# A change to a kernel

A Trainium2 kernel in raw Bass. Each change is traced through the code before it is run; then its result is given, and at the end why.

## The inputs

From the reference program:

~~~python
D_MODEL = 1024
BATCH = 1
SEQ = 128
DEPTH = 2
DEC_BATCH = 1
DEC_SEQ = 512
PAST_LEN = 128
GRID_W = 64
HEAD_DIM = 64
Q_BLOCK = 128
EPS = 1e-6
ROPE_THETA = 10000.0
MIX_WIDTH = D_MODEL
N_EVEN = (DEPTH + 1) // 2
N_ODD = DEPTH // 2
POOL_WINDOWS = (2, 4, 8, 16)
POOL_GROUPS = len(POOL_WINDOWS)
POOL_WIDTH = MIX_WIDTH // 4
POOL_GW = POOL_WIDTH // POOL_GROUPS
B_HEADS = (MIX_WIDTH - POOL_WIDTH) // HEAD_DIM
B_KV = B_HEADS // 3
EVEN_SIZES = (POOL_WIDTH, B_HEADS * HEAD_DIM, B_KV * HEAD_DIM, B_KV * HEAD_DIM)
C_HEADS = MIX_WIDTH // 2 // HEAD_DIM
C_KV = C_HEADS // 4
C_WINDOW = 128
D_HEADS = MIX_WIDTH // 2 // HEAD_DIM
NA_ROWS = 8
NA_COLS = 16
ODD_SIZES = (C_HEADS * HEAD_DIM, C_KV * HEAD_DIM, C_KV * HEAD_DIM,
             D_HEADS * HEAD_DIM, D_HEADS * HEAD_DIM, D_HEADS * HEAD_DIM)
D_FF = 2816
CONV_W = 3
kernel_name = 'hybrid_diffusion_prefix_trunk_step'
~~~

The reference program's inputs, by name, type and shape:

~~~text
x_prompt: float32 [1, 128, 1024]
x_sample: float32 [1, 512, 1024]
cache_b_k: float32 [1, 1, 128, 4, 64]
cache_b_v: float32 [1, 1, 128, 4, 64]
cache_c_k: float32 [1, 1, 128, 2, 64]
cache_c_v: float32 [1, 1, 128, 2, 64]
cache_d_k: float32 [1, 1, 128, 8, 64]
cache_d_v: float32 [1, 1, 128, 8, 64]
c: float32 [1, 1024]
c_ctx: float32 [1024]
w_mod: float32 [2, 1024, 6144]
b_mod: float32 [2, 6144]
g_mix_pre: float32 [2, 1024]
g_mix_post: float32 [2, 1024]
g_ffn_pre: float32 [2, 1024]
g_ffn_post: float32 [2, 1024]
w_in_even: float32 [1, 1024, 1536]
w_pool: float32 [1, 4, 64, 64]
pool_scale: float32 [1, 256]
g_q_b: float32 [1, 64]
g_k_b: float32 [1, 64]
w_in_odd: float32 [1, 1024, 2304]
sink_c: float32 [1, 8]
rpb_d: float32 [1, 8, 15, 31]
w_mix_out: float32 [2, 1024, 1024]
w_ffn_in: float32 [2, 1024, 5632]
w_ffn_conv: float32 [2, 3, 5632]
w_ffn_out: float32 [2, 2816, 1024]
~~~

## The kernel

This version passes the check below. Parts that the changes do not touch are left out, as marked.

~~~python
from contextlib import ExitStack
import concourse.bass as bass
from concourse import mybir
from concourse.alu_op_type import AluOpType as ALU
F32 = mybir.dt.float32
F32R = mybir.dt.float32r
ACT = mybir.ActivationFunctionType
AX = mybir.AxisListType
P = 128
D = 1024
KD = D // P
NS = 512
NP = 128
NT = NS + NP
HT = NT // 2
DH = 64
SCALE = DH ** -0.5
EPS = 1e-6
FH = 11
# ... lines 20 to 26 left out
SLOT = FH * P
CTX0, PR0 = NS, NS + NP
POOL_STEPS = 18
# ... lines 30 to 41 stand in the diff
    def __init__(self, kind, step):
        self.kind, self.pair, self.half = kind, step // JOBS, step % 2
        self.t = step % JOBS // 2
        self.prompt = self.t == 4
        near = (max(self.t - 1, 0), min(self.t + 1, 3)) if kind == "C" else (0, 3)
        self.tiles = [] if self.prompt else list(range(near[0], near[1] + 1))
        self.lo = NS - P * len(self.tiles)
        self.scaled = kind == "C" or (kind == "D" and not self.prompt)
        self.split = kind != "C" and not self.prompt
        self.q0 = P * self.t
        self.vctx = 5 if self.prompt else 4
        self.kctx = PR0 if self.prompt else CTX0
        self.latent = 8 * self.pair + min(step % JOBS, 8)
    def head_col(self, it):
        if self.kind == "B":
            return DH * it + DH * (6 * self.pair + 3 * self.half)
        if self.kind == "C":
            return DH * 2 * it + DH * (self.pair + 4 * self.half)
        return 4 * DH * it + (512 + DH * (2 * self.pair + self.half))
    def v_col(self, it):
        if self.kind == "B":
            return 0 * it + P * self.pair + DH * self.half
        if self.kind == "C":
            return DH * self.half
# ... lines 66 to 71 stand in the diff
    with ExitStack() as ctx:
        place = [16512]
        def at(name, shape, dt, byte):
            return nc.alloc_sbuf_tensor_at(name, shape, dt, offset=byte)
        def sb(name, shape, dt=F32):
            n = 4
            for s in shape[1:]:
                n *= s
            t = at(name, shape, dt, place[0])
            place[0] += (n + 31) // 32 * 32
            return t
        def sem(name):
            return ctx.enter_context(nc.semaphore(name))
# ... lines 85 to 87 left out
        whi = sb("whi", [P, 2, SLOT], F32R)
        wlo = sb("wlo", [P, 2, SLOT], F32R)
# ... lines 90 to 101 left out
        onesd = sb("onesd", [P, P])
        onesh = sb("onesh", [P, P])
        wpool = sb("wpool", [P, 2, P])
        wconv = sb("wconv", [P, 88, 3])
        cvec = sb("cvec", [P, 2 * KD])
# ... lines 107 to 112 stand in the diff
        coef = sb("coef", [P, 2, 2, 4, KD])
        small = sb("small", [P, 2 + 2 + 8])
        pscale = small[:, 0:2]
        gqk = small[:, 2:4]
        sink = small[:, 4:12]
        stat8 = sb("stat8", [P, 7, 2])
# ... lines 119 to 134 left out
        mh = over("mh", [P, 2, 1024], F32R)
        ml = over("ml", [P, 2, 1024], F32R)
# ... lines 137 to 140 left out
        osb = y[:, :, :].rearrange("p k n -> p (k n)").rearrange("p (t d) -> p t d", t=5)
        yf = y[:, :, :].rearrange("p k n -> p (k n)")
        def ring(base, n, width, where=work):
# ... lines 144 to 154 left out
        apad = ring(0, 2, AW)
        ptmp = ring(2 * AW, 2, AW)
        pfo = [work[:, i * AW:i * AW + NT] for i in range(2)]
# ... lines 158 to 164 stand in the diff
        fsh = yf[:, 2560:3072]
        ft1 = yf[:, 3072:3584]
        ft2 = yf[:, 3584:4096]
        fqn = yf[:, 4096:4608]
        ps = ctx.enter_context(nc.psum_tensor("ps", [P, 8, 512], F32))
        psf = ps[:, :, :].rearrange("p b n -> p (b n)")
        bankA = [ps[:, 0, 0:HT], ps[:, 2, 0:HT]]
        bankB = [ps[:, 1, 0:HT], ps[:, 3, 0:HT]]
# ... lines 173 to 178 stand in the diff
        s_unit = sem("unit_multiplied")
        s_fa = sem("first_half_read")
        s_fb = sem("second_half_read")
        s_const = sem("constants_loaded")
# ... lines 183 to 191 left out
        s_mhi = sem("mod_weights_hi")
        s_mlo = sem("mod_weights_lo")
        s_mod = sem("mod_multiplied")
        s_mblk = sem("mod_block_done")
        s_mrow = sem("mod_rows_copied")
        s_mt = sem("mod_rows_turned")
        s_modb = sem("mod_biased")
        s_coef = sem("coefficients_ready")
# ... lines 200 to 228 left out
        s_ptb = sem("turned_ctx_copied")
        s_o = sem("values_summed")
        s_den = sem("denominator_ready")
        s_rinv = sem("inverse_denominator")
        s_oe = sem("attention_out_ready")
# ... lines 234 to 251 left out
        CONSTS = [("cos", cos[:, :]), ("sin", sin[:, :]), ("maskc", maskc[:, :]), ("maskd", maskd[:, :]),
# ... lines 253 to 255 left out
        n_const = len(CONSTS)
# ... lines 257 to 260 left out
        def scores_of(job, s):
            if job.split:
                return ps[:, 2 * s:2 * s + 2, 0:HT]
            return psf[:, 1024 * s + job.lo:1024 * s + NT]
        def mod_col(layer, part, stream):
# ... lines 266 to 299 stand in the diff
            sp.wait_ge(s_out, 16 * 4)
            sp.wait_ge(s_outx, 16)
        @block.scalar
        def _(act):
            def hi(s, kk, pair):
                act.wait_ge(s_raw[s], 16 * pair + 16)
                act.wait_ge(s_unit, 2 * pair + (s + 1))
                nc.scalar.activation(whi[:, s, 0:kk * P], raw[:, s, 0:kk * P], ACT.Copy).then_inc(s_hi, 1)
            def pairs(phase, evac, skip_first=0):
                u0, n = UNITS[phase]
                nxt = PHASES.index(phase) + 1
                kk = kchunks(phase)
                knext = kchunks(PHASES[nxt]) if nxt < len(PHASES) else None
                def body(h, k2):
                    for s in range(2):
                        act.wait_ge(s_unit, 2 * h + (u0 + s + 3))
# ... lines 316 to 319 left out
            def run(phase, evac):
                body, n, kk, knext = pairs(phase, evac)
# ... lines 322 to 328 left out
            def copy_a(dst, s):
                nc.scalar.activation(dst, bankA[s], ACT.Copy).then_inc(s_fa, 1)
            def square(k, n, src, s):
                act.wait_ge(s_stat, k + (8 * n + 1))
                act.nop(nofuse=True)
                nc.scalar.activation(sq[s], src, ACT.Square).then_inc(s_sq, 1)
# ... lines 335 to 340 left out
            def pre_norm(layer, which):
                n = norm_index(layer, which)
# ... lines 343 to 348 stand in the diff
                        act.wait_ge(s_hl, 2 * h + (hidx + s + 1))
                        for st, f, t in SEG:
                            last = nc.scalar.activation(
                                hf[s][:, f:t], tn[s][:, f:t], ACT.Identity,
                                scale=coef[:, layer, st, which, bass.ds(2 * h + s, 1)],
                                bias=mod_col(layer, part, st)[:, bass.ds(2 * h + s, 1)])
                        last.then_inc(s_tu, 1)
# ... lines 356 to 365 left out
            for name, dst in CONSTS:
                act.dma_start(dst, a[name]).then_inc(s_const, 16)
            act.dma_start(qk[:, 6:8, CTX0:PR0], a["kctx0"]).then_inc(s_ctx, 16)
            act.dma_start(v[:, 4, 0:2 * P], a["vctx0"]).then_inc(s_ctx, 16)
            act.wait_ge(s_cvec, 16)
            nc.scalar.activation(csilu[:, :], cvec[:, :], ACT.Silu).then_inc(s_csilu, 1)
# ... lines 372 to 390 stand in the diff
                    act.wait_ge(s_unit, 2 * pair + (s + 3))
                    hi(s, k2, pair + 1)
                    copy_a(dsts[s], s)
            def value_pair(pair, col):
                act.wait_ge(s_unit, 2 * pair + 4)
                for s in range(2):
                    hi(s, KD, pair + 1)
                nc.scalar.activation(v[:, 0:2, bass.ds(col, 2 * P)], ps[:, 0, :], ACT.Copy).then_inc(s_fa, 2)
# ... lines 399 to 403 left out
            with act.Fori(0, 4) as h:
                for s in range(2):
                    c = 2 * h + s
                    act.wait_ge(s_fa, c + 5)
                    act.wait_ge(s_fb, c + 5)
# ... lines 409 to 416 left out
            def attention(kind):
                g0, its, _ = GROUPS[kind]
                nj, jb = 2 * JOBS, JOBS * g0
                with act.Fori(0, its) as it:
                    for step in range(nj + 1):
                        if step < nj:
                            job = Job(kind, step)
                            jv = nj * it + (jb + step)
                            s = step % 2
                            act.wait_ge(s_neg, jv + 1)
                            act.wait_ge(s_pt, jv + 1)
                            act.wait_ge(s_rinv, jv + 1)
                            if kind == "C":
                                act.nop(nofuse=True)
                                nc.scalar.activation(stat8[:, 2, s:s + 1], sink[:, bass.ds(2 * it + (job.pair + 4 * job.half), 1)], ACT.Exp,
                                                     bias=stat8[:, 1, s:s + 1]).then_inc(s_es, 1)
                            dst = pb[:, s, job.lo:NT]
                            src, sc = (dst, 1.0) if job.scaled else (scores_of(job, s), SCALE)
                            if job.split:
                                dst = dst.rearrange("p (b n) -> p b n", b=2)
                                src = src if not job.scaled else dst
                            nc.scalar.activation(dst, src, ACT.Exp, bias=stat8[:, 1, s:s + 1],
                                                 scale=sc, accum_out=stat8[:, 3, s:s + 1]).then_inc(s_p, 1)
                        if step >= 1:
                            job = Job(kind, step - 1)
                            jv = nj * it + (jb + step - 1)
                            if not job.prompt:
                                act.wait_ge(s_pt, jv + 3)
# ... lines 445 to 450 stand in the diff
                    e = first_event + c
                    s = c % 2
# ... lines 453 to 462 left out
            def y_phase(phase, norm, copies, squares):
                u0, n = UNITS[phase]
                def f(h, s, u):
                    if copies:
                        copy_a(part(y, 2 * h + s, 0, HT), s)
                    if squares:
                        act.wait_ge(s_fa, u + 3)
                        act.wait_ge(s_fb, u + 3)
                        square(2 * h + s, norm, chunk(y, 2 * h + s), s)
                run(phase, f)
            def ffn_half(layer, half):
                phase = (layer, f"fin{half}")
                u0 = UNITS[phase][0]
# ... lines 476 to 527 left out
        def _(dve):
            V = nc.vector
            def lo(s, kk, u):
                dve.wait_ge(s_hi, u + 1)
                V.tensor_tensor(wlo[:, s, 0:kk * P], raw[:, s, 0:kk * P], whi[:, s, 0:kk * P].bitcast(F32),
                                ALU.subtract).then_inc(s_lo, 1)
            def run(phase, evac):
                u0, n = UNITS[phase]
                nxt = PHASES.index(phase) + 1
                kk = kchunks(phase)
# ... lines 538 to 550 left out
            def copy_b(dsts, s):
                f = 0
                for dst in dsts:
                    n = HT if len(dsts) == 1 else (NS - HT, NP)[f > 0]
                    last = V.tensor_copy(dst, bankB[s][:, f:f + n])
                    f += n
                last.then_inc(s_fb, 1)
            def unit_pair(pair, dsts, k2=KD):
                for s in range(2):
                    dve.wait_ge(s_unit, 2 * pair + (s + 3))
# ... lines 561 to 567 left out
            def pre_norm(layer, which):
# ... lines 569 to 571 left out
                with dve.Fori(0, KD // 2) as h:
                    for s in range(2):
                        dve.wait_ge(s_hh, 2 * h + (hidx + s + 1))
                        V.tensor_tensor(chunk(hl, 2 * h + s), hf[s], chunk(hh, 2 * h + s).bitcast(F32),
                                        ALU.subtract).then_inc(s_hl, 1)
# ... lines 577 to 582 stand in the diff
                        for st, f, t in SEG:
                            xs = part(x, 2 * h + s, f, t - f)
                            last = V.scalar_tensor_tensor(
                                out=xs, in0=tn[s][:, f:t], scalar=coef[:, layer, st, which, bass.ds(2 * h + s, 1)],
                                in1=xs, op0=ALU.mult, op1=ALU.add)
                        last.then_inc(s_tu, 1)
# ... lines 589 to 616 stand in the diff
                V.tensor_copy(v[:, 2:4, bass.ds(col, 2 * P)], ps[:, 1, :].rearrange("p (t n) -> p t n", t=2))
                V.tensor_copy(v[:, 5, bass.ds(col, 2 * P)], ps[:, 2, 0:2 * P]).then_inc(s_fb, 2)
                for s in range(2):
                    lo(s, KD, 2 * pair + (s + 2))
# ... lines 621 to 625 left out
            def head_norm(c, g):
# ... lines 627 to 631 left out
                V.scalar_tensor_tensor(out=fqn, in0=part(qk, c, 0, NS), scalar=g, in1=frec[:, 0:NS], op0=ALU.mult,
                                       op1=ALU.mult).then_inc(s_fn, 1)
                V.scalar_tensor_tensor(out=pr, in0=pr, scalar=g, in1=frec[:, NS:NT], op0=ALU.mult,
                                       op1=ALU.mult).then_inc(s_fn, 1)
# ... lines 636 to 651 left out
            def attention(kind):
                g0, its, _ = GROUPS[kind]
                nj, jb = 2 * JOBS, JOBS * g0
                with dve.Fori(0, its) as it:
                    for step in range(nj + 2):
                        if step < nj:
                            job = Job(kind, step)
                            s = step % 2
                            jv = nj * it + (jb + step)
# ... lines 661 to 667 left out
                            if kind == "C":
# ... lines 669 to 672 left out
                                dve.wait_ge(s_ss, nj * it + (step + 1))
                                V.tensor_reduce(stat8[:, 0, s:s + 1], sbuf, AX.X,
                                                ALU.max).then_inc(s_mx, 1)
                                dve.wait_ge(s_mx, jv + 1)
                                V.tensor_scalar(negm, stat8[:, 0, s:s + 1],
                                                sink[:, bass.ds(2 * it + (job.pair + 4 * job.half), 1)], -1.0,
                                                ALU.max, ALU.mult).then_inc(s_neg, 1)
                            else:
                                if job.scaled:
# ... lines 682 to 688 left out
                                    V.tensor_scalar(pb[:, s, NS:NT], ps[:, 2 * s + 1, NS - HT:HT], SCALE, None,
                                                    ALU.mult).then_inc(s_ss, 1)
                                    dve.wait_ge(s_ss, 16 * it + (40 + job.latent + 1))
                                    scores = sbuf
                                V.tensor_reduce(stat8[:, 0, s:s + 1], scores, AX.XY if job.split and not job.scaled
                                                else AX.X, ALU.max).then_inc(s_mx, 1)
                                dve.wait_ge(s_mx, jv + 1)
                                V.tensor_scalar(negm, stat8[:, 0, s:s + 1], -1.0 if job.scaled else -SCALE, None,
                                                ALU.mult).then_inc(s_neg, 1)
                        if 1 <= step <= nj:
                            job = Job(kind, step - 1)
                            s = (step - 1) % 2
                            jv = nj * it + (jb + step - 1)
                            dve.wait_ge(s_p, jv + 3)
                            dve.wait_ge(s_oe, jv + 1)
                            total = stat8[:, 3, s:s + 1]
                            if kind == "C":
                                V.tensor_tensor(stat8[:, 4, s:s + 1], total, stat8[:, 2, s:s + 1],
                                                ALU.add).then_inc(s_den, 1)
                                dve.wait_ge(s_den, nj * it + step)
                                total = stat8[:, 4, s:s + 1]
                            V.reciprocal(stat8[:, 5, s:s + 1], total).then_inc(s_rinv, 1)
                            dve.wait_ge(s_pt, jv + 3)
                            dve.wait_ge(s_o, jv + 1)
                            V.tensor_copy(pts[:, s, NS:NT], ps[:, 5, 0:NP]).then_inc(s_ptb, 1)
                        if step >= 2:
                            job = Job(kind, step - 2)
                            s = step % 2
                            jv = nj * it + (jb + step - 2)
                            dve.wait_ge(s_o, jv + 3)
# ... lines 719 to 724 stand in the diff
                    s = c % 2
                    dve.wait_ge(s_oth, oth0 + 2 * c + 2)
# ... lines 727 to 729 left out
                                    ALU.subtract).then_inc(s_otl, 1)
            for c in range(2):
# ... lines 732 to 737 stand in the diff
                    dve.wait_ge(s_fa, u0 + 2)
                    dve.wait_ge(s_fb, u0 + 2)
                def f(h, s, u, split):
                    if add:
                        ya = part(y, 2 * h + s, 0, HT)
                        yb = part(y, 2 * h + s, HT, HT)
                        V.tensor_tensor(ya, bankA[s], ya, ALU.add).then_inc(s_fa, 1)
                        V.tensor_tensor(yb, bankB[s], yb, ALU.add).then_inc(s_fb, 1)
# ... lines 746 to 792 left out
            dve.wait_ge(s_unit, 2 * p1 + 12 + 3)
            copy_b((qk[:, 12, HT:NS], qk[:, 12, PR0:PR0 + NP]), 0)
            lo(0, KD, 2 * p1 + 14)
            dve.wait_ge(s_unit, 2 * p1 + 13 + 3)
            V.tensor_copy(v[:, 5, 0:P], context[1]).then_inc(s_fb, 1)
# ... lines 798 to 804 stand in the diff
                dve.wait_ge(s_fro, r + 1)
                V.tensor_copy(fqn, part(qk, c, 0, NS)).then_inc(s_fn, 2)
                rope(c, r)
            with dve.Fori(0, 4) as c:
                rope_plain(c, c + 8)
            rope_plain(12, 12)
# ... lines 811 to 816 stand in the diff
            ffn(1)
            post_norm(1, 3)
        @block.gpsimd
        def _(pool):
            G = nc.gpsimd
            def scale_rows(n, src):
                pool.wait_ge(s_rec, n + 1)
                with pool.Fori(0, KD // 2) as h:
                    for s in range(2):
                        pool.wait_ge(s_tu, 2 * h + (8 * n + s + 1))
                        G.tensor_tensor(tn[s], chunk(src, 2 * h + s), rec, ALU.mult).then_inc(s_t, 1)
            def rope_sin(n, r0):
                with pool.Fori(r0, r0 + n) as r:
                    pool.wait_ge(s_fsh, r + 1)
                    G.tensor_tensor(ft1, fsh, sin[:, :], ALU.mult).then_inc(s_ft1, 1)
            def clear_q(n):
                for q in (qh, ql):
                    G.memset(q[DH:P, :, 0, :].bitcast(F32), 0.0).then_inc(s_qzero, 1)
                    G.memset(q[0:DH, :, 1, :].bitcast(F32), 0.0).then_inc(s_qzero, 1)
# ... lines 836 to 841 left out
            def stage(kind, it, i):
                g0, _, st0 = GROUPS[kind]
# ... lines 844 to 914 left out
            pool.wait_ge(s_unit, UNITS[(1, "in")][0] + 2)
# ... lines 916 to 920 left out
            def mask_bias(e, n):
                pool.wait_ge(s_eload[e], 16 * n)
                r = erow[e].rearrange("p (r c) -> p r c", c=64)
# ... lines 924 to 933 stand in the diff
            pool.wait_ge(s_ctx1, 32)
            pool.dma_start(o["k1"], qk[:, 8:13, PR0:PR0 + NP]).then_inc(s_out, 16)
# ... lines 936 to 960 left out
        def _(pe):
            T = nc.tensor
# ... lines 963 to 967 left out
            def unit(s, u, kk, hi, lo):
# ... lines 969 to 971 left out
                for k in range(kk):
                    for n, (w, h) in enumerate(((whi, hi), (whi, lo), (wlo, hi))):
                        st, sp_ = k == 0 and n == 0, k == kk - 1 and n == 2
                        T.matmul(bankA[s], slot(w, s, k), h[:, k, 0:HT], start=st, stop=sp_)
                        last = T.matmul(bankB[s], slot(w, s, k), h[:, k, HT:NT], start=st, stop=sp_)
                last.then_inc(s_unit, 1)
            def unit_v(s, u):
# ... lines 979 to 981 left out
                for t in range(5):
                    out = latent[s][:, t * P:(t + 1) * P] if t < 4 else context[s]
                    for k in range(KD):
                        for n, (w, h) in enumerate(((whi, hh), (whi, hl), (wlo, hh))):
                            last = T.matmul(out, h[:, k, t * P:(t + 1) * P], slot(w, s, k),
                                            start=k == 0 and n == 0, stop=k == KD - 1 and n == 2)
                last.then_inc(s_unit, 1)
            def pair_v(u):
                pe.wait_ge(s_lo, u + 2)
                pe.wait_ge(s_fa, u + 2)
                pe.wait_ge(s_fb, u + 2)
                for t in range(5):
                    out = ps[:, t // 2, t % 2 * 2 * P:(t % 2 + 1) * 2 * P].rearrange("p (a n) -> p a n", a=2)
                    for k in range(KD):
                        for n, (w, h) in enumerate(((whi, hh), (whi, hl), (wlo, hh))):
                            last = T.matmul(out, h[:, k, t * P:(t + 1) * P], w[:, :, k * P:(k + 1) * P],
                                            start=k == 0 and n == 0, stop=k == KD - 1 and n == 2)
                last.then_inc(s_unit, 2)
            def dense(s, u):
                unit(s, u, KD, hh, hl)
            def stat(n, k, s):
                first, last = (k == 0, k == KD - 1) if isinstance(k, int) else (False, False)
                if first and n:
                    pe.wait_ge(s_std, 2 * n)
                pe.wait_ge(s_sq, k + (8 * n + 1))
                T.matmul(statA, onesd[:, :], sq[s][:, 0:HT], start=first, stop=last)
# ... lines 1008 to 1033 stand in the diff
                with pe.Fori(0, n) as h:
                    for s in range(2):
                        dense(s, 2 * h + (u0 + s))
# ... lines 1037 to 1039 left out
            with pe.Fori(0, 4) as h:
                for s in range(2):
                    c = 2 * h + s
                    pe.wait_ge(s_fsq, 2 * c + 2)
                    pe.wait_ge(s_fstd, 2 * c + 2)
                    T.matmul(statA, onesh[:, :], fsq[s][:, 0:HT], start=True, stop=True)
                    T.matmul(statB, onesh[:, :], fsq[s][:, HT:NT], start=True, stop=True).then_inc(s_fst, 1)
# ... lines 1047 to 1052 stand in the diff
                        if step + 1 < nj:
                            job = Job(kind, step + 1)
                            s = (step + 1) % 2
                            jv = nj * it + (jb + step + 1)
                            if (step + 1) % JOBS == 0:
                                pe.wait_ge(s_stage, 2 * copies * it + (st0 + copies * (job.pair + 1)))
                            pe.wait_ge(s_p, jv + 1)
# ... lines 1060 to 1067 left out
                            for n, (q, k) in enumerate(((qh, kh), (qh, kl), (ql, kh))):
                                for out, k0, w in runs:
                                    last = T.matmul(out, q[:, job.pair, job.half, job.q0:job.q0 + P],
                                                    k[:, kslot, k0:k0 + w], start=n == 0, stop=n == 2)
                            last.then_inc(s_sc, 1)
                        if 0 <= step < nj:
                            job = Job(kind, step)
                            s = step % 2
                            jv = nj * it + (jb + step)
                            pe.wait_ge(s_p, jv + 3)
                            pe.wait_ge(s_ptb, jv + 1)
# ... lines 1079 to 1082 left out
                            T.transpose(ps[:, 5, 0:P], pb[:, s, NS:NT], ident[:, :]).then_inc(s_pt, 1)
                        if step >= 1:
                            job = Job(kind, step - 1)
                            s = (step - 1) % 2
                            jv = nj * it + (jb + step - 1)
                            pe.wait_ge(s_ptb, jv + 2)
                            if not job.prompt:
                                pe.wait_ge(s_pta, 16 * it + (8 * g0 + job.latent + 2))
                            pe.wait_ge(s_oe, jv + 1)
                            keys = [(job.lo + P * i, t) for i, t in enumerate(job.tiles)] + [(NS, job.vctx)]
                            for i, (c, t) in enumerate(keys):
                                last = T.matmul(ps[:, 6 + s, 0:DH], pts[:, s, c:c + P],
# ... lines 1095 to 1101 stand in the diff
                    if c >= 2:
                        pe.wait_ge(s_otl, otl0 + 2 * (c - 1) + 2)
                    for t in range(5):
                        out = latent[s][:, t * P:(t + 1) * P] if t < 4 else context[s]
                        last = T.transpose(out, osb[:, t, c * P:(c + 1) * P], ident[:, :])
                    last.then_inc(s_otp, 1)
            pe.wait_ge(s_pool, POOL_STEPS)
            for c in range(2):
                T.matmul(latent[c], wpool[:, c, :], icnt[c][:, 0:NS], start=True, stop=True)
                T.matmul(context[c], wpool[:, c, :], icnt[c][:, NS:NT], start=True, stop=True).then_inc(s_otp, 1)
            pe.wait_ge(s_oe, 60 + 2)
            pe.wait_ge(s_pf, 4)
            turn(6, 2, 0 + 2, 2)
            def y_units(phase, n):
                u0, _ = UNITS[phase]
# ... lines 1117 to 1134 left out
            def ffn(layer):
                pe.wait_ge(s_hl, 8 * (2 * layer + 2) + 2)
                for half in range(2):
# ... lines 1138 to 1140 left out
                    if half == 0:
                        u0, n = UNITS[(layer, "fout0")]
# ... lines 1143 to 1156 left out
            u1 = UNITS[(1, "in")][0]
            dense_pairs(u1, 6)
            dense(0, u1 + 12)
            unit_v(1, u1 + 13)
            with pe.Fori(0, 2) as h:
# ... lines 1162 to 1167 stand in the diff
            y_units((1, "mix"), 5)
            stats(6)
            ffn(1)
def kernel(x_prompt, x_sample, cache_b_k, cache_b_v, cache_c_k, cache_c_v, cache_d_k, cache_d_v,
           c, c_ctx, w_mod, b_mod, g_mix_pre, g_mix_post, g_ffn_pre, g_ffn_post,
# ... lines 1173 to 1199 left out
    w8, w11, conv = [], [], []
    for layer, w_in in ((0, even), (1, odd)):
# ... lines 1202 to 1216 left out
    before, after, zero = np.where(j >= i, 0.0, low), np.where(j <= i, 0.0, low), np.zeros((P, P))
# ... lines 1218 to 1243 left out
    odd_k = np.concatenate([cache_d_k[0, 0].reshape(NP, 512), cache_c_k[0, 0].reshape(NP, 128)], axis=1)
    odd_v = np.concatenate([cache_c_v[0, 0].reshape(NP, 128), cache_d_v[0, 0].reshape(NP, 512)], axis=1)
# ... lines 1246 to 1252 stand in the diff
        "gains": gains_in, "small": small_in, "wpool": wp, "wconv": np.concatenate(conv, axis=1),
        "kctx0": feature_major(cache_b_k[0, 0].reshape(NP, 256)), "vctx0": cache_b_v[0, 0].reshape(NP, 256),
# ... lines 1255 to 1274 left out
~~~

## The check

Each version is built for the chip and then run in the instruction-level simulator with its race detector on. The run must end, and the outputs must be finite and agree with the reference within bounds. A version can fail by a data race, a semaphore race, a deadlock, NaN or inf, wrong values, a read of memory that it has not written, or a refusal by the build. The simulator fills memory that was never written with NaN and refuses most reads of bytes that still belong to an earlier tile.

## Change 1, to the kernel above

~~~diff
--- before.py
+++ after.py
@@ -30,12 +30,18 @@
 RPB = 15 * 64
 UNITS = {}
 NU = 0
-for _l, _in in ((0, 12), (1, 18)):
-    for _kind, _count in (("in", _in), ("mix", 8), ("fin0", 22), ("fout0", 8), ("fin1", 22), ("fout1", 8)):
+for _l, _in, _mod in ((0, 12, 48), (1, 18, 32)):
+    for _kind, _count in (("in", _in), ("mod", _mod), ("mix", 8), ("fin0", 22), ("fout0", 8), ("fin1", 22), ("fout1", 8)):
         UNITS[(_l, _kind)] = (NU, _count)
         NU += _count
 PHASES = list(UNITS)
-RUNS = [(8, 42), (FH, 8), (8, 22), (FH, 8), (8, 48), (FH, 8), (8, 22), (FH, 8)]
+RUNS = [("w8", 12), ("wmod", 48), ("w8", 30), ("w11", 8), ("w8", 22), ("w11", 8),
+        ("w8", 18), ("wmod", 32), ("w8", 30), ("w11", 8), ("w8", 22), ("w11", 8)]
+MOD0 = 16
+MB = 256
+MOD_TILES = {"B": (0, 0, 16, {1 + i: i for i in range(16)}), "C": (1, 0, 8, {1 + 2 * i: i for i in range(8)}),
+             "D": (1, 16, 8, {1 + 2 * i: i for i in range(8)})}
+MOD_BLOCK0 = {0: MOD0 // 2, 1: MOD0 // 2 + 24}
 GROUPS = {"B": (0, 3, 4), "C": (6, 2, 54), "D": (10, 2, 86)}
 JOBS = 10
 class Job:
@@ -66,6 +72,14 @@
         return 4 * DH * it + (P + DH * (2 * self.pair + self.half))
     def mask_from(self):
         return {0: P, 1: 0, 2: 0, 3: 4 * P, 4: 3 * P}[self.t]
+def mod_tile(kind, it, step):
+    layer, first, n, at_step = MOD_TILES[kind]
+    if step not in at_step:
+        return None
+    m = at_step[step]
+    u0 = UNITS[(layer, "mod")][0] + first
+    return m, n * it + (u0 + m), n // 2 * it + (u0 + m - m % 2) // 2, n // 2 * it + (
+        MOD_BLOCK0[layer] + (first + m) // 2)
 def kchunks(phase):
     return FH if phase[1].startswith("fout") else KD
 def program(nc, a, o):
@@ -107,6 +121,7 @@
         csilu = sb("csilu", [P, 2 * KD])
         cst = sb("cst", [P, KD, 4], F32R)
         sel = sb("sel", [4, 2])
+        mrow = sb("mrow", [4, 2, MB])
         bmod = sb("bmod", [P, 96])
         mod = sb("mod", [P, 2, 96, ])
         gains = sb("gains", [P, 2, 4, KD])
@@ -158,7 +173,6 @@
         icnt = ring(4 * AW, 2, NT)
         erow = ring(0, 4, RPB)
         pts = work[:, 3968:5248].rearrange("p (s n) -> p s n", s=2)
-        mrow = [yf[0:4, i * 512:(i + 1) * 512] for i in range(2)]
         fsq = [yf[:, i * NT:(i + 1) * NT] for i in range(2)]
         fstd = yf[:, 1280:1920]
         frec = yf[:, 1920:2560]
@@ -173,6 +187,8 @@
         latent = [ps[:, 0, :], ps[:, 2, :]]
         context = [ps[:, 1, 0:NP], ps[:, 3, 0:NP]]
         statA, statB = ps[:, 5, 0:HT], ps[:, 6, 0:HT]
+        macc = [ps[0:4, 5, MB:2 * MB], ps[0:4, 7, MB:2 * MB]]
+        mcol = 64
         s_raw = [sem("weights_loaded_0"), sem("weights_loaded_1")]
         s_hi = sem("weights_hi")
         s_lo = sem("weights_lo")
@@ -266,34 +282,35 @@
             c = 48 * layer + 8 * part
             return mod[:, stream, c:c + KD]
         SEG = ((0, 0, NS), (1, NS, NT))
+        def coefs_ready(layer, which):
+            return {(0, 0): 2, (0, 1): 10, (0, 2): 10, (0, 3): 10, (1, 0): 10}.get((layer, which), 16)
         def norm_index(layer, which):
             return 4 * layer + which
         @block.sync
         def _(sp):
-            w8, w11 = a["w8"], a["w11"]
             def load(src, s, width):
                 return sp.dma_start(raw[:, s, 0:width], src.rearrange("a p n -> (a p) n")).then_inc(s_raw[s], 16)
             sp.dma_start(cvec[:, :], a["cvec"]).then_inc(s_cvec, 16)
             for s in range(4):
                 sp.dma_start(mraw[s], a["wmod"][s]).then_inc(s_mraw[s], 16)
             for s in range(2):
-                load(w8[s:s + 1], s, KD * P)
+                load(a["w8"][s:s + 1], s, KD * P)
             sp.dma_start(x[:, :, :].rearrange("p k n -> p (k n)"), a["x"]).then_inc(s_x, 16)
-            with sp.Fori(1, 24) as it:
+            with sp.Fori(1, MOD0 // 4) as it:
                 for s in range(4):
                     sp.wait_ge(s_mlo, 4 * it + s - 3)
                     sp.dma_start(mraw[s], a["wmod"][bass.ds(4 * it + s, 1)].rearrange("a p n -> (a p) n")
                                  ).then_inc(s_mraw[s], 16)
             u = 0
-            base = {8: 0, FH: 0}
-            for kk, n in RUNS:
-                src = w8 if kk == 8 else w11
+            base = {"w8": 0, "w11": 0, "wmod": MOD0}
+            for name, n in RUNS:
+                src, kk = a[name], FH if name == "w11" else KD
                 first = 1 if u == 0 else 0
                 with sp.Fori(first, n // 2) as h:
                     for s in range(2):
                         sp.wait_ge(s_lo, 2 * h + (u + s - 1))
-                        load(src[bass.ds(2 * h + (base[kk] + s), 1)], s, kk * P)
-                base[kk] += n
+                        load(src[bass.ds(2 * h + (base[name] + s), 1)], s, kk * P)
+                base[name] += n
                 u += n
             sp.wait_ge(s_tu, 64 + 2)
             sp.dma_start(o["x"], x[:, :, :].rearrange("p k n -> p (k n)")).then_inc(s_outx, 16)
@@ -343,6 +360,7 @@
                 part = 0 if which == 0 else 3
                 hidx = 8 * (2 * layer + which // 2)
                 deviation(n)
+                act.wait_ge(s_coef, coefs_ready(layer, which))
                 with act.Fori(0, KD // 2) as h:
                     for s in range(2):
                         act.wait_ge(s_t, 2 * h + (8 * n + s + 1))
@@ -372,19 +390,18 @@
             act.wait_ge(s_csilu, 1)
             nc.scalar.activation(cst[:, :, 0:2], csilu[:, :].rearrange("p (k s) -> p k s", s=2),
                                  ACT.Copy).then_inc(s_cst, 1)
-            with act.Fori(0, 24) as b:
+            with act.Fori(0, MOD0 // 4) as b:
                 for s in range(4):
                     act.wait_ge(s_mraw[s], 16 * b + 16)
                     act.wait_ge(s_mod, 4 * b + s + 1)
                     nc.scalar.activation(mh[:, s % 2, :], mraw[s], ACT.Copy).then_inc(s_mhi, 1)
             for s in range(2):
                 hi(s, KD, 0)
-            act.wait_ge(s_mlo, 96)
+            act.wait_ge(s_mlo, MOD0)
             act.wait_ge(s_x, 16)
             with act.Fori(0, 4) as h:
                 for s in range(2):
                     square(2 * h + s, 0, chunk(x, 2 * h + s), s)
-            act.wait_ge(s_coef, 16)
             pre_norm(0, 0)
             def unit_pair(pair, dsts, k2=KD):
                 for s in range(2):
@@ -445,6 +462,9 @@
                                 act.wait_ge(s_o, jv + 1)
                                 nc.scalar.activation(pts[:, (step - 1) % 2, job.lo:NS], ps[:, 4, job.lo:NS],
                                                      ACT.Copy).then_inc(s_pta, 1)
+                        tile = mod_tile(kind, it, step - 1)
+                        if tile:
+                            hi(tile[0] % 2, KD, tile[2] + 1)
             attention("B")
             def mix_in_hi(n, first_event, dst0, wait_pool=False):
                 for c in range(n):
@@ -577,6 +597,7 @@
             def post_norm(layer, which):
                 n = norm_index(layer, which)
                 reciprocal(n)
+                dve.wait_ge(s_coef, coefs_ready(layer, which))
                 with dve.Fori(0, KD // 2) as h:
                     for s in range(2):
                         dve.wait_ge(s_t, 2 * h + (8 * n + s + 1))
@@ -589,28 +610,31 @@
             dve.wait_ge(s_cst, 1)
             V.tensor_tensor(cst[:, :, 2:4], csilu[:, :].rearrange("p (k s) -> p k s", s=2), cst[:, :, 0:2].bitcast(F32),
                             ALU.subtract).then_inc(s_cst, 1)
-            with dve.Fori(0, 12) as h:
+            with dve.Fori(0, MOD0 // 4) as h:
                 for b in range(2):
-                    for s in range(4):
-                        dve.wait_ge(s_mhi, 8 * h + 4 * b + s + 1)
+                    for s in (2 * b, 2 * b + 1):
+                        dve.wait_ge(s_mhi, 4 * h + s + 1)
                         V.tensor_tensor(ml[:, s % 2, :], mraw[s], mh[:, s % 2, :].bitcast(F32),
                                         ALU.subtract).then_inc(s_mlo, 1)
                     dve.wait_ge(s_mblk, 2 * h + b + 1)
-                    V.tensor_copy(mrow[b], ps[0:4, 5 + b, :]).then_inc(s_mrow, 1)
+                    V.tensor_copy(mrow[:, b, :], macc[b]).then_inc(s_mrow, 1)
             for s in range(2):
                 lo(s, KD, s)
-            dve.wait_ge(s_mt, 24)
-            dve.wait_ge(s_const, 16 * n_const)
-            for st in range(2):
-                V.tensor_tensor(mod[:, st, :], ps[:, 4, 0:192].rearrange("p (c s) -> p s c", s=2)[:, st, :], bmod[:, :],
-                                ALU.add).then_inc(s_modb, 1)
-            dve.wait_ge(s_modb, 2)
-            for layer in range(2):
+            mod_steps = [0, 0]
+            def finish_mod(c0, c1, blocks, which):
+                dve.wait_ge(s_mt, blocks)
                 for st in range(2):
-                    for w in range(4):
+                    V.tensor_tensor(mod[:, st, c0:c1], ps[:, 7, mcol:mcol + 2 * (c1 - c0)].rearrange(
+                        "p (c s) -> p s c", s=2)[:, st, :], bmod[:, c0:c1], ALU.add).then_inc(s_modb, 1)
+                mod_steps[0] += 2
+                dve.wait_ge(s_modb, mod_steps[0])
+                for layer, w in which:
+                    for st in range(2):
                         m = mod_col(layer, (1, 2, 4, 5)[w], st)
                         V.scalar_tensor_tensor(out=coef[:, layer, st, w, :], in0=m, scalar=1.0 if w % 2 == 0 else 0.0,
                                                in1=gains[:, layer, w, :], op0=ALU.add, op1=ALU.mult).then_inc(s_coef, 1)
+            dve.wait_ge(s_const, 16 * n_const)
+            finish_mod(0, 16, 8, [(0, 0)])
             pre_norm(0, 0)
             def value_pair(pair, col):
                 dve.wait_ge(s_unit, 2 * pair + 4)
@@ -719,6 +743,14 @@
                             dve.wait_ge(s_rinv, jv + 3)
                             V.tensor_scalar(osb[:, job.t, bass.ds(job.head_col(it), DH)], ps[:, 6 + s, 0:DH],
                                             stat8[:, 5, s:s + 1], None, ALU.mult).then_inc(s_oe, 1)
+                        tile = mod_tile(kind, it, step - 1)
+                        if tile:
+                            m, u, _, block_ = tile
+                            if m % 2:
+                                dve.wait_ge(s_unit, u + 3)
+                                dve.wait_ge(s_mt, block_ - 1)
+                                V.tensor_copy(mrow[:, m // 2 % 2, :], macc[m // 2 % 2]).then_inc(s_mrow, 1)
+                            lo(m % 2, KD, u + 2)
             attention("B")
             def mix_in_lo(n, oth0, dst0):
                 for c in range(n):
@@ -732,6 +764,7 @@
                 dve.wait_ge(s_oth, c + 1)
                 V.tensor_tensor(hl[:, c, :], pfo[c], hh[:, c, :].bitcast(F32), ALU.subtract).then_inc(s_otl, 1)
             mix_in_lo(6, 2, 2)
+            finish_mod(16, 64, 32, [(0, 1), (0, 2), (0, 3), (1, 0)])
             def y_phase(phase, add):
                 u0, n = UNITS[phase]
                 if add:
@@ -798,7 +831,7 @@
             lo(1, KD, 2 * p1 + 15)
             with dve.Fori(0, 2) as h:
                 value_pair(h + (p1 + 7), 256 * h + P)
-            u1 = UNITS[(1, "mix")][0]
+            u1 = UNITS[(1, "mod")][0]
             dve.wait_ge(s_fa, u1 + 2)
             dve.wait_ge(s_fb, u1 + 2)
             def rope_plain(c, r):
@@ -811,6 +844,7 @@
             attention("C")
             attention("D")
             mix_in_lo(8, 14, 0)
+            finish_mod(64, 96, 48, [(1, 1), (1, 2), (1, 3)])
             y_phase((1, "mix"), False)
             post_norm(1, 1)
             pre_norm(1, 2)
@@ -924,10 +958,10 @@
                 G.tensor_tensor(r, r, maskd[:, :].unsqueeze(1).to_broadcast([P, 15, 64]), ALU.add).then_inc(s_e, 1)
             for e in range(4):
                 load_bias(e, e)
-            pool.wait_ge(s_unit, UNITS[(1, "mix")][0] + 2)
+            pool.wait_ge(s_unit, UNITS[(1, "mod")][0] + 2)
             clear_q(2)
             rope_sin(5, 8)
-            u1 = UNITS[(1, "mix")][0]
+            u1 = UNITS[(1, "mod")][0]
             pool.wait_ge(s_fro, 13 + 1)
             pool.wait_ge(s_fa, u1 + 2)
             pool.wait_ge(s_fb, u1 + 2)
@@ -1008,26 +1042,27 @@
                 T.matmul(statB, onesd[:, :], sq[s][:, HT:NT], start=first, stop=last).then_inc(s_stat, 1)
             pe.wait_ge(s_cst, 2)
             pe.wait_ge(s_const, 16 * n_const)
-            with pe.Fori(0, 12) as h:
+            def mod_matmuls(m, b, hi, lo):
+                for kk in range(4):
+                    k = 4 * (m % 2) + kk
+                    T.matmul(macc[b], cst[:, k, :], hi[:, kk * MB:(kk + 1) * MB], start=k == 0, stop=False)
+                    last = T.matmul(macc[b], cst[:, k, :], lo[:, kk * MB:(kk + 1) * MB], start=False,
+                                    stop=k == KD - 1)
+                return last
+            def mod_turn(b, col):
+                for j in range(2):
+                    last = T.matmul(ps[:, 7, bass.ds(col + 2 * j, 2)], mrow[:, b, j * P:(j + 1) * P], sel[:, :],
+                                    start=True, stop=True)
+                last.then_inc(s_mt, 1)
+            with pe.Fori(0, MOD0 // 4) as h:
                 for b in range(2):
-                    for s in range(4):
-                        pe.wait_ge(s_mlo, 8 * h + 4 * b + s + 1)
-                        for kk in range(2):
-                            k = 2 * s + kk
-                            T.matmul(ps[0:4, 5 + b, :], cst[:, k, :], mh[:, s % 2, kk * 512:(kk + 1) * 512],
-                                     start=k == 0, stop=False)
-                            last = T.matmul(ps[0:4, 5 + b, :], cst[:, k, :], ml[:, s % 2, kk * 512:(kk + 1) * 512],
-                                            start=False, stop=k == KD - 1)
-                        if s < 3:
-                            last.then_inc(s_mod, 1)
-                    last.then_inc(s_mblk, 1)
+                    for s in range(2):
+                        pe.wait_ge(s_mlo, 4 * h + 2 * b + s + 1)
+                        last = mod_matmuls(s, b, mh[:, s, :], ml[:, s, :])
+                        last.then_inc(s_mod if s == 0 else s_mblk, 1)
                     pe.wait_ge(s_mrow, 2 * h + b + 1)
-                    for j in range(4):
-                        last = T.matmul(ps[:, 4, bass.ds(16 * h + (8 * b + 2 * j), 2)], mrow[b][:, j * P:(j + 1) * P],
-                                        sel[:, :], start=True, stop=True)
-                        if j == 0:
-                            last.then_inc(s_mod, 1)
-                    last.then_inc(s_mt, 1)
+                    pe.sem_inc(s_mod, 1)
+                    mod_turn(b, 8 * h + (mcol + 4 * b))
             for k in range(KD):
                 stat(0, k, k % 2)
             def dense_pairs(u0, n):
@@ -1047,6 +1082,7 @@
             def attention(kind):
                 g0, its, st0 = GROUPS[kind]
                 nj, jb = 2 * JOBS, JOBS * g0
+                first_block = MOD_TILES[kind][1] // 2
                 copies = 10 if kind == "D" else 8
                 with pe.Fori(0, its) as it:
                     for step in range(-1, nj + 1):
@@ -1095,7 +1131,23 @@
                                                 v[:, t, bass.ds(job.v_col(it), DH)], start=i == 0,
                                                 stop=i == len(keys) - 1)
                             last.then_inc(s_o, 1)
+                        tile = mod_tile(kind, it, step - 2)
+                        if tile and tile[0] % 2:
+                            m, _, _, block_ = tile
+                            pe.wait_ge(s_mrow, block_ + 1)
+                            mod_turn(m // 2 % 2, 2 * MOD_TILES[kind][2] * it + (mcol + 4 * (first_block + m // 2)))
+                        tile = mod_tile(kind, it, step)
+                        if tile:
+                            m, u, _, block_ = tile
+                            pe.wait_ge(s_lo, u + 1)
+                            if m % 2 == 0:
+                                pe.wait_ge(s_mrow, block_ - 1)
+                            mod_matmuls(m, m // 2 % 2, whi[:, m % 2, :], wlo[:, m % 2, :]).then_inc(s_unit, 1)
+            def skip_mod_units(layer):
+                pe.sem_inc(s_fa, UNITS[(layer, "mod")][1])
+                pe.sem_inc(s_fb, UNITS[(layer, "mod")][1])
             attention("B")
+            skip_mod_units(0)
             def turn(n, e0, otl0, chunk0):
                 for c in range(n):
                     s = c % 2
@@ -1162,6 +1214,7 @@
                 pair_v(2 * h + (u1 + 14))
             attention("C")
             attention("D")
+            skip_mod_units(1)
             pe.wait_ge(s_oe, 140 + 2)
             turn(8, 8, 14, 0)
             pe.wait_ge(s_otl, 30)
@@ -1246,7 +1299,7 @@
     arrays = {
         "x": feature_major(tokens).reshape(P, KD * NT),
         "w8": np.concatenate(w8, axis=0), "w11": np.concatenate(w11, axis=0),
-        "wmod": w_mod.reshape(2, 4, 2, P, 12, 512).transpose(0, 4, 1, 3, 2, 5).reshape(96, P, 1024),
+        "wmod": w_mod.reshape(2, 2, 4, P, 24, MB).transpose(0, 4, 1, 3, 2, 5).reshape(96, P, 1024),
         "sel": np.array([[1, 0], [0, 1], [1, 0], [0, 1]]),
         "bmod": np.concatenate([cols(b_mod[0]), cols(b_mod[1])], axis=1),
         "cvec": np.stack([cols(c[0]), cols(c_ctx)], axis=2).reshape(P, 2 * KD),
~~~

### Trace

1. Hunks in order.
 - Tables: `UNITS` gains "mod" phases (48 and 32 units); `RUNS` is by name; `MOD0`, `MB`, `MOD_TILES`, `MOD_BLOCK0` and `mod_tile` are new.
 - SBUF: new `mrow` [4,2,256] fp32, 2048 bytes per partition; the `yf` alias is removed.
 - PSUM: `macc` in banks 5 and 7, columns 256:512, partitions 0:4; turned columns start at `mcol` = 64 of bank 7 (was bank 4).
 - `coefs_ready` sets thresholds on `s_coef` in both norms.
 - SP: 16 tiles in the prologue, the other 80 through `raw`.
 - ACT: shorter prologue; `hi` inside attention.
 - DVE: shorter prologue, `finish_mod` three times, `macc` copy and `lo` inside attention.
 - GpSimd and DVE: `u1` moves to the "mod" phase.
 - PE: `mod_matmuls`, `mod_turn`, work inside attention, `skip_mod_units`.
 - Host: `wmod` layout.

2. Unit numbers. Layer 0: in 0..11, mod 12..59, mix 60..67, fin0 68..89, fout0 90..97, fin1 98..119, fout1 120..127. Layer 1: in 128..145, mod 146..177, mix from 178. `RUNS` sums 12, 48, 30, 8, 22, 8 = 128, then 18, 32, 30, 8, 22, 8. The `wmod` base goes 16, 64, 96, which matches the 96 host tiles. Load of unit n waits `s_lo` >= n-1, so `lo` of unit n-2 has read that raw slot. This closes.

3. Host layout. Axes become layer, block of 256, half of K, p, chunk in half, column: 2*24*2 = 96 tiles of 4*256 = 1024. The device takes `k = 4 * (m % 2) + kk`. They agree.

4. Prologue, h=0, b=0. Tiles 0 and 1 fill `mh` slots 0 and 1. Tile 0's last matmul increments `s_mod`, tile 1's increments `s_mblk`. DVE copies `macc[0]`, `s_mrow` = 1, then `pe.sem_inc(s_mod, 1)`. Could this sequencer increment run ahead of the matmul that reads slot 1? It follows `pe.wait_ge(s_mrow, ...)`, and DVE only raised that after `s_mblk`, which the matmul raises on completion. It closes. Last trip h=3: block 7, turned columns 64+24+4 = 92..95; `s_mt` ends at 8. Both tiles of a block are adjacent on PE, with no other matmul in the bank between them.

5. Threshold counts. `finish_mod(0,16,8)` gives 2 increments of `s_coef`, the second gives 8 (10), the third 6 (16). `coefs_ready` says 2, 10, 16. Blocks 8..31 give 24 turns, `s_mt` = 32; layer 1 gives 16 more, 48. Columns: B uses 64+32*it+4*(m//2), up to 159 for 96 columns; C and D cover 64..127 for 32 chunks times 2. Both match the reads.

6. Operand slots in attention. For B, m=0 is at step 1, unit 12. `value_pair` of the last "in" pair converts units 12 and 13. ACT at its step 2 calls `hi(0, KD, 7)`, waiting `s_unit` >= 15. The unit waits elsewhere use unit number plus 3 for completion, so unit 12 is complete. DVE then makes `lo` of unit 14, and PE step 3 waits `s_lo` >= 15. The middle tile m=8 is unit 20 at step 9; the last, it=2 m=15, is unit 59 and prefetches unit 61, a mix weight. No slot is overwritten early.

7. Cycle check. PE step 4 turns block 8 after `s_mrow` 9, raised at DVE step 3, which waits `s_unit` of unit 13 from PE step 2. PE step 2 needs ACT step 2 and DVE step 2, whose added work waits only for PE step 1. No cycle appears. The last B turn is at step 18, within `range(-1, nj + 1)`.

8. `skip_mod_units(0)` adds 48 to `s_fa` and `s_fb` after attention, keeping them aligned to unit 60. The printed waits at layer 1's `u1 + 2` use the value before the skip. The rest of `mix_in_hi` is left out, so no finding is drawn here.

9. PSUM accumulation in attention. The group for one block spans two tiles: `start=k == 0`, so the even tile starts it and the odd tile (k = 4..7) never sets start. Does another start strike the same bank and quadrant in between? Take B block 9: m=2 at PE step 3 and m=3 at PE step 4, `macc[1]` in bank 7, quadrant 0. PE program order at step 4:
 - values of job 3, s=1: `T.matmul(ps[:, 6 + s, 0:DH], ...` with `start=i == 0`, output on 128 partitions of bank 7;
 - turn of block 8, because `mod_tile(kind, it, 2)` is m=1: `mod_turn` into `ps[:, 7, ...]` with `start=True`, all partitions;
 - then `mod_matmuls(3, 1, ...)` with start False throughout.
 The Trainium skill's page "PSUM — Partial Sum Buffer" states that a first_mm matmul clears the written bits of the whole 2 KiB bank on every quadrant it writes, and that a later matmul without it overwrites where the bit is clear. The data from k=0..3 remains, but the k=4 hi matmul overwrites columns 256:512 instead of adding. Half of the contraction is lost.

10. Does a disjoint column range save it? No: columns 0:64 and 64+ lie in the same bank as 256:512, and the clear is by bank. Partition ranges overlap in quadrant 0. PE completes matmuls in issue order, so this happens on every schedule. The same occurs at m=6,7 (steps 7 and 8, job 7 in bank 7), and in C and D: m=2 at step 5, m=3 at step 7, with job 5's values in bank 7 at step 6. For bank 5, `T.transpose(ps[:, 5, 0:P], ...)` falls between m=0 and m=1; its flag is not printed, so bank 7 alone carries the finding.

11. Effect. `finish_mod(16, 64, ...)` turns the truncated sums into `mod` and `coef` for gates, shifts and scales of layer 0 parts 2..5 and layer 1 parts 0 and 1. These enter branches of both layers, so outputs that depend on them differ grossly yet stay finite: the lost terms are finite and nothing divides by them.

12. Bank sharing between engines. PE step k transposes job k into bank 5, then may write `macc[0]`, while DVE copies `ps[:, 5, 0:NP]` for job k at its step k+1. The last `lo` that PE waited for is at DVE step k-1, and DVE's prior steps wait only for the mod tile of step k-1. Nothing orders the two. DVE reading `ps[:, 7, 0:DH]` after `s_o` against the following `mod_turn` is alike. The bytes are disjoint, so this is a possible bank conflict rather than a byte race; the same skill page says it is an error only when the accesses coincide.

13. Weighing. The counts, layouts and slots close. Step 9 loses half of each sum whenever a group sits in bank 7, on every schedule. Step 12 is a missing order by bank that depends on timing or on how strictly the detector counts banks, and could stop the run earlier. The certain fault ranks first: finite wrong modulation values are expected, with a bank conflict as the second possibility.

Verdict before the run: it gives wrong values (chance of passing: 7 in 100).

### Result

The version failed with a data race.

~~~text
PsumBankConflict: PSUM bank conflict (core 0): DVE READ(ps) and the earlier PE WRITE(ps) both use PSUM bank 5, partitions 0-31, and nothing orders them: the earlier instruction is PE instruction #817 and engine DVE is only synchronized with PE instructions through #804.
Prior Instruction I-7864 :  PE Matmult out=[dt.float32@ps_set+2816:[[4096, 4], [1, 256]]] in=[dt.float32r@wlo_53_set+768:[[2816, 128], [1, 256]], dt.float32r@cst_70_set+12:[[32, 128], [1, 4]]] start_tensor_calc=False stop_tensor_calc=False tile_size=(128, 32) tile_position=(0, 0)  update:S[unit_multiplied]++1
Current Instruction I-3404 : DVE TensorCopy wait:S[values_summed]>=R[DVE_tmp_3376] out=[dt.float32@work_58_set+5120:[[5248, 128], [1, 128]]] in=[dt.float32@ps_set+2560:[[4096, 128], [1, 128]]]  update:S[turned_ctx_copied]++1
~~~

## Trying a fix

Step 12 found this: DVE's `values_summed` copy reads ps+2560, bank 5, while the PE matmul at ps+2816, `unit_multiplied`, is #817 and DVE is synchronized only through #804. Bank 7 is alike, and step 9's lost half needs cure too: modulation needs its own bank.

~~~diff
--- before.py
+++ after.py
@@ -188,5 +188,5 @@
         context = [ps[:, 1, 0:NP], ps[:, 3, 0:NP]]
         statA, statB = ps[:, 5, 0:HT], ps[:, 6, 0:HT]
-        macc = [ps[0:4, 5, MB:2 * MB], ps[0:4, 7, MB:2 * MB]]
+        macc = [ps[0:4, 7, MB:2 * MB]] * 2
         mcol = 64
         s_raw = [sem("weights_loaded_0"), sem("weights_loaded_1")]
@@ -742,5 +742,5 @@
                             dve.wait_ge(s_o, jv + 3)
                             dve.wait_ge(s_rinv, jv + 3)
-                            V.tensor_scalar(osb[:, job.t, bass.ds(job.head_col(it), DH)], ps[:, 6 + s, 0:DH],
+                            V.tensor_scalar(osb[:, job.t, bass.ds(job.head_col(it), DH)], ps[:, 6, 0:DH],
                                             stat8[:, 5, s:s + 1], None, ALU.mult).then_inc(s_oe, 1)
                         tile = mod_tile(kind, it, step - 1)
@@ -1125,12 +1125,12 @@
                             if not job.prompt:
                                 pe.wait_ge(s_pta, 16 * it + (8 * g0 + job.latent + 2))
-                            pe.wait_ge(s_oe, jv + 1)
+                            pe.wait_ge(s_oe, jv + 2)
                             keys = [(job.lo + P * i, t) for i, t in enumerate(job.tiles)] + [(NS, job.vctx)]
                             for i, (c, t) in enumerate(keys):
-                                last = T.matmul(ps[:, 6 + s, 0:DH], pts[:, s, c:c + P],
+                                last = T.matmul(ps[:, 6, 0:DH], pts[:, s, c:c + P],
                                                 v[:, t, bass.ds(job.v_col(it), DH)], start=i == 0,
                                                 stop=i == len(keys) - 1)
                             last.then_inc(s_o, 1)
-                        tile = mod_tile(kind, it, step - 2)
+                        tile = mod_tile(kind, it, step - 1)
                         if tile and tile[0] % 2:
                             m, _, _, block_ = tile
@@ -1142,5 +1142,5 @@
                             pe.wait_ge(s_lo, u + 1)
                             if m % 2 == 0:
-                                pe.wait_ge(s_mrow, block_ - 1)
+                                pe.wait_ge(s_mrow, block_)
                             mod_matmuls(m, m // 2 % 2, whi[:, m % 2, :], wlo[:, m % 2, :]).then_inc(s_unit, 1)
             def skip_mod_units(layer):
~~~

Bank 7 now holds only modulation: each turn waits for the DVE copy of its block and precedes the next even tile, so no start falls inside a sum. Values share bank 6, where PE waits for the previous job's output at `jv + 2`; DVE reaches it from PE's preceding step, so no cycle appears. The risk is a left-out use of bank 7, or a hidden fault in the `s_fa` and `s_fb` skips. Chance of passing: 77 in 100.

The patched version passed the check.

The run shows no bank conflict in the patched version and values within the bounds; it was not run on a chip. The reported pair is not ordered by the patch: its two accesses no longer share a bank. The patch cures the fault: modulation leaves bank 5 and values leave bank 7. It gives up the second `macc` buffer and the overlap of one job's values with the previous job's read. The `s_mrow` change to `block_` adds no order, since each previous turn already waited for that count. No hunk was tested alone.

## Why change 1 failed

The message sets the deciding rule: a shared bank and partitions need an order between the two engines, despite disjoint columns. The kernel before the change ran no modulation matmuls in attention, so no modulation write could meet DVE's reads of banks 5 and 7 there.

A chip is at risk too. The Trainium skill's PSUM page says a TensorE write coinciding with a VectorE read in one bank and quadrant raises PSUM_COLLISION and mostly corrupts the read.

The trace in hindsight. Step 12 found the pair, but called it "a possible bank conflict rather than a byte race". Step 13 then said it "depends on timing or on how strictly the detector counts banks" and ranked it second. The check lists a data race as a failure, and step 12 itself wrote "Nothing orders the two". A missing order is met in B's first trip, whereas wrong values need a finished run.

Step 9 stands by the code and the PSUM page: job 3's values with `start=i == 0` clear bank 7's bits between m = 2 and m = 3. It is a second fault that no run showed alone. The patched version lacks it: values leave bank 7, and each turn comes after the odd tile and before the next even one.

Step 12's bank 7 remark also holds: DVE reads `ps[:, 7, 0:DH]` while later turns or mod matmuls are unordered with it. No run shows that pair.

To carry over. When new matmuls go into a PSUM bank that another stage also uses, require an order between the accesses of any two engines to one bank and quadrant even for disjoint columns, or move one of them to another bank, and rank an unordered pair in the first trip above a fault seen only in final values. Check as well that no start matmul of another output hits the same bank and quadrant between the matmuls of an accumulation group.
